# A change to a kernel

A Trainium2 kernel in Tile. Each change is traced through the code before it is run; then its result is given, and at the end why.

## The inputs

From the reference program:

~~~python
D_MODEL = 1024
BATCH = 1
SEQ = 128
DEPTH = 2
DEC_BATCH = 1
DEC_SEQ = 512
PAST_LEN = 128
GRID_W = 64
N_EVEN = (DEPTH + 1) // 2
N_ODD = DEPTH // 2
D_FF = 2816
N_MOD = 9
A_HEADS = 4
A_DK = 128
A_DV = 128
A_W = A_HEADS * A_DK
B_HEADS = 4
B_DK = 64
B_DV = 128
B_QK = B_HEADS * B_DK
B_V = B_HEADS * B_DV
GATE_RANK = 16
GLA_TAU = 16.0
CHUNK = 64
AB_SPLIT = (A_W, A_W, A_W, A_W, A_W, B_QK, B_QK, B_V, B_V, GATE_RANK, GATE_RANK)
AB_IN = sum(AB_SPLIT)
AB_OUT = A_W + B_V
C_HEADS = 16
C_KV_HEADS = 4
C_GROUPS = C_HEADS // C_KV_HEADS
C_HEAD_DIM = 64
C_Q = C_HEADS * C_HEAD_DIM
C_KV = C_KV_HEADS * C_HEAD_DIM
C_SPLIT = (C_Q, C_KV, C_KV)
C_IN = C_Q + 2 * C_KV
WINDOW = 128
BLOCK = 128
ROPE_AXIS_DIM = C_HEAD_DIM // 2
ROPE_FREQS = ROPE_AXIS_DIM // 2
ROPE_BASE = 10000.0
ALPHA = (2.0 * DEPTH) ** 0.25
BETA = (8.0 * DEPTH) ** -0.25
LN_EPS = 1e-5
RMS_EPS = 1e-6
NEG_BIG = -1e30
kernel_name = "hybrid_hgrn2_gla_swa_prefix_dit_step"
~~~

The reference program's inputs, by name, type and shape:

~~~text
x_prompt: float32 [1, 128, 1024]
x_sample: float32 [1, 512, 1024]
state_hgrn: float32 [1, 1, 2, 4, 128, 128]
state_gla: float32 [1, 1, 2, 4, 64, 128]
cache_k: float32 [1, 1, 128, 4, 64]
cache_v: float32 [1, 1, 128, 4, 64]
c: float32 [1, 1024]
c_ctx: float32 [1024]
w_mod: float32 [2, 1024, 9216]
b_mod: float32 [2, 9216]
ln_g: float32 [2, 3, 1024]
ln_b: float32 [2, 3, 1024]
ffn_w1: float32 [2, 2, 1024, 2816]
ffn_w3: float32 [2, 2, 1024, 2816]
ffn_w2: float32 [2, 2, 2816, 1024]
w_in_ab: float32 [1, 1024, 4128]
hgrn_lb: float32 [2, 2, 512]
gla_gate_up: float32 [1, 2, 16, 256]
gla_gate_b: float32 [1, 2, 256]
norm_a: float32 [1, 128]
norm_b: float32 [1, 128]
w_out_ab: float32 [1, 1024, 1024]
w_qkv_c: float32 [1, 1024, 1536]
sink_c: float32 [1, 16]
w_out_c: float32 [1, 1024, 1024]
~~~

## The kernel

This version passes the check below. Parts that the changes do not touch are left out, as marked.

~~~python
import math
from contextlib import ExitStack, nullcontext
import numpy as np
import concourse.bass as bass
import concourse.tile as tile
from concourse import mybir
from concourse._compat import with_exitstack
F32 = mybir.dt.float32
F32R = mybir.dt.float32r
BF16 = mybir.dt.bfloat16
U8 = mybir.dt.uint8
AF = mybir.ActivationFunctionType
ALU = mybir.AluOpType
AX = mybir.AxisListType
P = 128
D = 1024
KT = D // P
NTT = 5
NTOK = NTT * P
FF = 2816
FT = FF // P
ALPHA = 4.0 ** 0.25
LN_EPS = 1e-5
RMS_EPS = 1e-6
DOWN = {1: (0, 1), 3: (2,), 4: (3, 4), 6: (5, 6), 8: (7, 8), 10: (9, 10)}
DOWN_DIRECT = {4: (0, 1, 2, 3), 9: (4, 5, 6, 7, 8), 10: (9, 10)}
PLAIN = 2
HALF = NTOK // 2
NCH = NTOK // 64
@with_exitstack
def tile_backbone(ctx, tc, A):
    nc = tc.nc
    PS = bass.MemoryType.PSUM
    const = ctx.enter_context(tc.tile_pool(name="const", bufs=1))
    xp = ctx.enter_context(tc.tile_pool(name="xp", bufs=1))
    hp = ctx.enter_context(tc.tile_pool(name="hp", bufs=1))
    gp = ctx.enter_context(tc.tile_pool(name="gp", bufs=1))
    lnp = ctx.enter_context(tc.tile_pool(name="lnp", bufs=2))
    rawp = ctx.enter_context(tc.tile_pool(name="rawp", bufs=2))
    wp = ctx.enter_context(tc.tile_pool(name="wp", bufs=4))
    sm = ctx.enter_context(tc.tile_pool(name="sm", bufs=4))
    pst = ctx.enter_context(tc.tile_pool(name="pst", bufs=2, space=PS))
    def cload(name, shape, src, dt=F32):
        t = const.tile(shape, dt, name=name)
        nc.gpsimd.dma_start(t, src)
        return t
    self32 = lnp.tile([4, 2, P], F32, tag="hf", name="self32")
    nc.sync.dma_start(self32, A["sel"])
    ident = cload("ident", [P, P], A["ident"])
    x = [xp.tile([P, D], F32, name=f"x{t}") for t in range(NTT)]
    sel = const.tile([4, 2, P], F32R, name="sel")
    nc.scalar.copy(sel, self32)
    mhalf = const.tile([P, 8], F32, name="mhalf")
# ... lines 54 to 56 left out
    modc = [const.tile([P, 2, 72], F32, name=f"modc{l}") for l in range(2)]
    state = {}
    def after_pow(on=True):
        return tc.issue_after(state["pow"]) if on and "pow" in state else nullcontext()
    def pow_mhalf(dst, src, n):
        state["pow"] = nc.gpsimd.tensor_tensor(dst, src, mhalf[:, 0:n], op=ALU.pow).ins
    def split(raw, dst):
        nc.scalar.copy(dst[:, 0], raw)
        nc.vector.tensor_tensor(dst[:, 1], raw, dst[:, 0].bitcast(F32), op=ALU.subtract)
    def wunit(src, pool=None):
        raw = rawp.tile([P, D], F32, tag="raw", name="raw")
        nc.sync.dma_start(raw, src)
        w = (pool or wp).tile([P, 2, D], F32R, tag="w", name="w")
        split(raw, w)
        return w
    def mm3(out, lhi, llo, rhi, rlo, start, stop, **kw):
        nc.tensor.matmul(out, lhi, rhi, start=start, stop=False, **kw)
        nc.tensor.matmul(out, lhi, rlo, start=False, stop=False, **kw)
        nc.tensor.matmul(out, llo, rhi, start=False, stop=stop, **kw)
    hcur = {}
    def new_h():
        hcur["h"] = hp.tile([P, 2, KT, NTOK], F32R, tag="h", name="h")
    def mod_dot(l, ch, raw, cb, mp, vs=(0, 1)):
        for v in vs:
            j = mp.tile([P, D], BF16, tag="junk", name="junk")
            nc.vector.scalar_tensor_tensor(j, raw, 1.0, cb[v], op0=ALU.mult, op1=ALU.mult,
                                           accum_out=modc[l][:, v, ch:ch + 1])
    def mod_chunk(l, ch, cb, mp):
        raw = lnp.tile([P, D], F32, tag="hf", name="mraw")
        with after_pow():
            nc.sync.dma_start(raw, A["wmod"][l, ch])
        mod_dot(l, ch, raw, cb, mp)
    def mod_part_done(l, part):
        sl = slice(part * 8, part * 8 + 8)
        for v in range(2):
            nc.vector.tensor_tensor(modc[l][:, v, sl], modc[l][:, v, sl], bmod[:, l, sl], op=ALU.add)
    def gate_tile(l, part, half, pool=None):
        g = gp.tile([P, 2, D], F32, tag="gate", name="gate")
        gs = sm.tile([P, 8, 2, 2], F32R, tag="gs", name="gs", bufs=1)
        for v in range(2):
            col = modc[l][:, v, part * 8:part * 8 + 8]
            nc.scalar.copy(gs[:, :, v, 0], col)
            nc.vector.tensor_tensor(gs[:, :, v, 1], col, gs[:, :, v, 0].bitcast(F32), op=ALU.subtract)
        for q in range(2):
            if pool is None:
                row = lnp.tile([4, 512], F32R, tag="hf", name="grow")
            else:
                row = pool.tile([4, 512], F32R, tag="junk", name="grow")
            pt = pst.tile([4, 512], F32, tag="t", name="gpt")
            for i in range(4):
                nc.tensor.transpose(pt[:, i * P:(i + 1) * P],
                                    gs[:, q * 4 + i].rearrange("p a b -> p (a b)").bitcast(F32), ident)
            nc.scalar.copy(row, pt)
            for v in range(2):
                ps = pst.tile([P, 512], F32, tag="t", name="gps")
                nc.tensor.matmul(ps, sel[:, v], row, start=True, stop=True)
                nc.scalar.activation(g[:, v, q * 512:(q + 1) * 512], ps, AF.Copy, scale=0.5 if half else 1.0)
        return g
    abc = [const.tile([P, 2, 2, KT], F32, name=f"abc{i}") for i in range(2)]
    def affine_cols(i, l, part_shift, part_scale, ln):
        ab = abc[i]
        for v in range(2):
            s = modc[l][:, v, part_scale * 8:part_scale * 8 + 8]
            sh = modc[l][:, v, part_shift * 8:part_shift * 8 + 8]
            gcol, bcol = lncol[:, 0, ln], lncol[:, 1, ln]
            nc.vector.scalar_tensor_tensor(ab[:, v, 0], s, 1.0, gcol, op0=ALU.add, op1=ALU.mult)
            nc.vector.scalar_tensor_tensor(ab[:, v, 1], s, 1.0, bcol, op0=ALU.add, op1=ALU.mult)
            nc.vector.tensor_tensor(ab[:, v, 1], ab[:, v, 1], sh, op=ALU.add)
        return ab
    def to_hidden(t, src, ab, quarters=(0, 1)):
        v = 1 if t == 4 else 0
        h = hcur["h"]
        sl = slice(t * P, (t + 1) * P)
        hf = lnp.tile([P, KT, P], F32, tag="hf", name="hf")
        for q in quarters:
            ps = pst.tile([P, 4, P], F32, tag="t", name="trps")
# ... lines 133 to 146 left out
    def ln_rows(ln, pool, tag, bufs):
        rows = []
        for i in range(2):
            t = pool.tile([P, D], F32, tag=tag, name="lnbc", bufs=bufs)
            nc.gpsimd.dma_start(t, A["lnrow"][ln, i].unsqueeze(0).to_broadcast([P, D]))
            rows.append(t)
        return rows
    stats = {}
    def half_stats(t, dh):
        if t not in stats:
            stats[t] = sm.tile([P, 2, 6], F32, tag=f"bst{t}", name=f"bst{t}", bufs=1)
        nc.vector.bn_stats(stats[t][:, dh], x[t][:, dh * 512:(dh + 1) * 512])
    def layer_norm(t, ab, rows=None, out=None, hidden=True):
        xt = x[t]
        mv = sm.tile([P, 2], F32, tag="mv", name="mv")
        ve = sm.tile([P, 1], F32, tag="ve", name="ve")
        if t in stats:
            nc.vector.bn_aggr(mv, stats.pop(t))
            nc.vector.tensor_scalar(ve, mv[:, 1:2], LN_EPS, None, op0=ALU.add)
        else:
            nm = sm.tile([P, 1], F32, tag="nmr", name="nmr")
            j = rows[2].tile([P, D], BF16, tag="junk", name="junk")
            nc.scalar.activation(j, xt, AF.Copy, accum_out=mv[:, 0:1])
            nc.vector.tensor_scalar(nm, mv[:, 0:1], -1.0 / D, None, op0=ALU.mult)
            nc.vector.tensor_scalar(mv[:, 0:1], mv[:, 0:1], 1.0 / D, None, op0=ALU.mult)
            j = rows[2].tile([P, D], BF16, tag="junk", name="junk")
            nc.scalar.activation(j, xt, AF.Square, bias=nm, accum_out=mv[:, 1:2])
            nc.vector.tensor_scalar(ve, mv[:, 1:2], 1.0 / D, LN_EPS, op0=ALU.mult, op1=ALU.add)
        rs = sm.tile([P, 1], F32, tag="rs", name="rs")
        pow_mhalf(rs, ve, 1)
        if out is None:
            nm = sm.tile([P, 1], F32, tag="nmr", name="nmr")
            nc.vector.tensor_scalar(nm, mv[:, 0:1], rs, -1.0, op0=ALU.mult, op1=ALU.mult)
            for h in range(2):
                sl = slice(h * 512, h * 512 + 512)
                nc.scalar.activation(xt[:, sl], xt[:, sl], AF.Identity, bias=nm, scale=rs)
            if hidden:
                to_hidden(t, xt, ab)
            return
        for h in range(2):
            sl = slice(h * 512, h * 512 + 512)
            nc.vector.scalar_tensor_tensor(xt[:, sl], xt[:, sl], mv[:, 0:1], rows[0][:, sl],
                                           op0=ALU.subtract, op1=ALU.mult)
        for h in range(2):
            sl = slice(h * 512, h * 512 + 512)
            if t < 4:
                nc.scalar.activation(xt[:, sl], xt[:, sl], AF.Copy, scale=rs)
                nc.gpsimd.tensor_tensor(xt[:, sl], xt[:, sl], rows[1][:, sl], op=ALU.add)
            else:
                nc.vector.scalar_tensor_tensor(xt[:, sl], xt[:, sl], rs, rows[1][:, sl], op0=ALU.mult, op1=ALU.add)
            nc.sync.dma_start(out[:, sl], xt[:, sl])
    def ln_affine(ln):
        rows = {}
        def one(i, t):
            if i not in rows:
                rows[i] = lnp.tile([P, D], F32, tag="hf", name="lnbc")
                nc.sync.dma_start(rows[i], A["lnrow"][ln, i].unsqueeze(0).to_broadcast([P, D]))
            for h in range(2):
                sl = slice(h * 512, h * 512 + 512)
                nc.vector.tensor_tensor(x[t][:, sl], x[t][:, sl], rows[i][:, sl], op=(ALU.mult, ALU.add)[i])
        return [lambda i=i, t=t: one(i, t) for i in range(2) for t in range(NTT)]
    def fold(t, dh, ps, gate, first, last, eng=None):
        sl = slice(dh * 512, dh * 512 + 512)
        v = 1 if t == 4 else 0
        tmp = sm.tile([P, 512], F32, tag="ftmp", name="ftmp", bufs=2)
        state["dve"] = nc.vector.tensor_tensor(tmp, ps, gate[:, v, sl], op=ALU.mult).ins
        if first:
            nc.vector.scalar_tensor_tensor(x[t][:, sl], x[t][:, sl], ALPHA, tmp, op0=ALU.mult, op1=ALU.add)
        else:
            (eng or nc.vector).tensor_tensor(x[t][:, sl], x[t][:, sl], tmp, op=ALU.add)
        if last:
            half_stats(t, dh)
    def start(cp, gq, psu, raws, product):
        early = {(0, 4): 0, (1, 1): 1, (1, 2): 2}
        crow = lnp.tile([4, D], F32, tag="hf", name="crow")
        nc.sync.dma_start(crow, A["crow"])
        cc = sm.tile([P, KT, 2], F32, tag="cc", name="cc", bufs=1)
        nc.scalar.dma_start(cc, A["ccol"])
        flat = [wp.tile([P, 2, D], F32R, tag="w", name="wst").rearrange("p a b -> p (a b)") for _ in range(4)]
        flat += [gq.tile([P, 2 * 2 * NTOK], F32R, tag="g", name="gst")[:, :2 * D] for _ in range(4)]
# ... lines 227 to 241 left out
        for v in range(2):
            t = cp.tile([P, D], F32, tag="cb", name="cb", bufs=2)
            for q in range(2):
                ps = psu.tile([P, 512], F32, tag="u", name="cbps")
# ... lines 246 to 250 left out
        ab = abc[0]
        for q in range(2):
            ps = psu.tile([P, 512], F32, tag="u", name="mps")
# ... lines 254 to 259 left out
            row = lnp.tile([2, 512], F32, tag="hf", name="mrow")
            nc.scalar.copy(row, ps[0:2])
            pt = pst.tile([P, 4, 2], F32, tag="t", name="mpt")
# ... lines 263 to 276 left out
    lbr = const.tile([P, 2, 2, 4], F32, name="lbr")
    nc.gpsimd.dma_start(lbr, A["hgrn_lb"])
    lb = const.tile([P, 2, 2, 4], F32, name="lb")
    mx = sm.tile([P, 2, 4], F32, tag="lbm", name="lbm")
# ... lines 281 to 288 left out
    def ffn_direct(li, gate_spec, fillers, nxt, ln):
        with ExitStack() as c2:
            rawp2 = c2.enter_context(tc.tile_pool(name="rawp2", bufs=2))
            gq = c2.enter_context(tc.tile_pool(name="gq", bufs=6))
            et = c2.enter_context(tc.tile_pool(name="et", bufs=2))
            cp = c2.enter_context(tc.tile_pool(name="cp", bufs=1))
            psu = c2.enter_context(tc.tile_pool(name="psu", bufs=6, space=PS))
            cb = []
            for v in range(2 if li > 0 else 0):
                t = cp.tile([P, D], F32, tag="cb", name="cb", bufs=2)
# ... lines 299 to 304 left out
            def rawtile(src):
                count["raw"] += 1
                t = (rawp if count["raw"] % 4 in (1, 2) else rawp2).tile([P, D], F32, tag="raw", name="raw")
                nc.sync.dma_start(t, src)
                return t
            def first_raws(j):
                for i in range(2):
                    first[i, j] = rawtile(A["w13"][li, 0, i, j])
            def wsplit(raw, home=None):
                if home is None:
                    w = wp.tile([P, 2, D], F32R, tag="w", name="w")
                else:
                    w = home.tile([P, 2, 2, NTOK], F32R, tag="g", name="gw").rearrange("p a b c -> p (a b c)")
                    w = w[:, :2 * D].rearrange("p (a b) -> p a b", a=2)
                split(raw, w)
                return w
            NP = FT // 2
# ... lines 322 to 325 left out
            def step(n):
                at["n"] += n
                with tc.issue_after(state["dve"]):
                    while todo and (ntodo - len(todo)) * (3 * NP - 4 - late) < ntodo * at["n"]:
                        todo.pop(0)(cb, cp)
            def up(p, gt):
                ws, banks = {}, {}
                h = hcur["h"]
                def unit(i, j):
                    if (i, j) not in ws:
                        ws[i, j] = wsplit(first[i, j] if (p, li) == (0, 0) else rawtile(A["w13"][li, p, i, j]))
                    return ws[i, j]
                def part(g, i, j):
                    w = unit(i, j)
                    for m in range(2):
                        if j == 0:
                            banks[g, i, m] = psu.tile([P, 512], F32, tag="u", name="aps")
                        for k in range(4):
                            o = m * 512 + k * P
                            r = h[:, :, 4 * j + k, g * HALF:(g + 1) * HALF]
                            mm3(banks[g, i, m][:, :HALF], w[:, 0, o:o + P], w[:, 1, o:o + P], r[:, 0], r[:, 1],
                                j + k == 0, j == 1 and k == 3)
# ... lines 348 to 366 left out
                for n, (g, i) in enumerate(order):
                    for j in range(1 if n < early else 0, 2):
                        part(g, i, j)
                    v = et.tile([P, HALF], F32, tag="s", name="s")
# ... lines 371 to 378 left out
            def mms(bank, w, g, t, start, stop):
                for i in range(2):
                    o = i * 512
                    mm3(bank, g[:, 0, i, t * P:(t + 1) * P], g[:, 1, i, t * P:(t + 1) * P],
                        w[:, 0, o:o + 512], w[:, 1, o:o + 512], start and i == 0, stop and i == 1)
            def down(pairs, gs):
                n = len(pairs)
                for dh in range(2):
                    banks = [psu.tile([P, 512], F32, tag="u", name="bps") for _ in range(NTT)]
# ... lines 388 to 396 left out
            def down_last(pairs, gs):
# ... lines 398 to 404 left out
                for t in range(NTT):
                    for dh in range(2):
                        bank = psu.tile([P, 512], F32, tag="u", name="bps")
# ... lines 408 to 414 left out
            def product(n):
                if n == 0:
                    gts[0] = gq.tile([P, 2, 2, NTOK], F32R, tag="g", name="g")
                    ups[0] = up(0, gts[0])
                next(ups[0])
            if li == 0:
                cb = start(cp, gq, psu, first_raws, product)
            for p in range(NP):
                if p not in gts:
                    gts[p] = gq.tile([P, 2, 2, NTOK], F32R, tag="g", name="g")
# ... lines 425 to 435 left out
    def ffn_last(li, gate_spec, ln, outs):
        with ExitStack() as c2:
            rawp2 = c2.enter_context(tc.tile_pool(name="rawp2", bufs=2))
            tq = c2.enter_context(tc.tile_pool(name="tq", bufs=1))
            gq = c2.enter_context(tc.tile_pool(name="gq", bufs=2))
            et = c2.enter_context(tc.tile_pool(name="et", bufs=1))
            cp = c2.enter_context(tc.tile_pool(name="cp", bufs=1))
            psu = c2.enter_context(tc.tile_pool(name="psu", bufs=6, space=PS))
            count = {"raw": 0}
            def rawtile(src):
                count["raw"] += 1
                t = (rawp if count["raw"] % 4 in (1, 2) else rawp2).tile([P, D], F32, tag="raw", name="raw")
                nc.sync.dma_start(t, src)
                return t
            h = hcur["h"]
            tt = tq.tile([P, 6 * 4 * HALF], F32R, tag="t", name="tt").rearrange("p (j a k n) -> p j a k n", j=3, a=2, k=4)
            R = {"B11": h[:, :, 0:4, 0:HALF], "B21": h[:, :, 4:8, 0:HALF], "B22": h[:, :, 4:8, HALF:],
                 "T1": h[:, :, 0:4, HALF:], "T2": tt[:, 0], "T3": tt[:, 1], "T4": tt[:, 2]}
            def wsplit(raw):
                w = wp.tile([P, 2, D], F32R, tag="w", name="w")
                split(raw, w)
                return w
            def temp(tag="m"):
                return et.tile([P, HALF], F32, tag=tag, name=tag, bufs=4 if tag == "m" else 2)
# ... lines 460 to 463 left out
                    def terms(eng, a, *rest):
                        dst = temp()
                        for op, b in rest:
                            ins = eng.tensor_tensor(dst, a, b, op=op).ins
                            a = dst
                        return dst, ins
                    def fin(name, raw, eng):
                        hi = R[name][:, 0, k]
                        nc.scalar.copy(hi, raw)
                        eng.tensor_tensor(R[name][:, 1, k], raw, hi.bitcast(F32), op=sub)
# ... lines 474 to 482 left out
            def gsplit(gt, v, fi, j):
                sl = slice(j * HALF, (j + 1) * HALF)
                hi = gt[:, 0, fi, sl]
                nc.scalar.copy(hi, v)
                state["dve"] = nc.vector.tensor_tensor(gt[:, 1, fi, sl], v, hi.bitcast(F32), op=ALU.subtract).ins
            def plain(p, gt, extra):
# ... lines 489 to 493 left out
                def part(g, i, j):
                    w = ws[i, j]
                    for m in range(2):
                        if j == 0:
                            banks[g, i, m] = psu.tile([P, 512], F32, tag="u", name="aps")
                        for k in range(4):
                            o = m * 512 + k * P
                            r = h[:, :, 4 * j + k, g * HALF:(g + 1) * HALF]
                            mm3(banks[g, i, m][:, :HALF], w[:, 0, o:o + P], w[:, 1, o:o + P], r[:, 0], r[:, 1],
                                j + k == 0, j == 1 and k == 3)
# ... lines 504 to 514 left out
            def pair(p, gt, lead):
# ... lines 516 to 518 left out
                X, Y, Z = {}, {}, {}
                def comb(dst, a, b, op):
                    (nc.vector if lead else nc.gpsimd).tensor_tensor(dst, a, b, op=op)
                def prods(banks, w, name, start):
                    for m in range(2):
                        if start:
                            banks[m] = psu.tile([P, 512], F32, tag="u", name="aps")
                        r = R[name]
                        for k in range(4):
                            o = m * 512 + k * P
                            mm3(banks[m][:, :HALF], w[:, 0, o:o + P], w[:, 1, o:o + P], r[:, 0, k], r[:, 1, k],
                                start and k == 0, k == 3, skip_group_check=True)
                def add(dst, a, b, op=ALU.add):
                    nc.vector.tensor_tensor(dst, a, b, op=op)
                def hidden(a, b, i, j):
                    add(a, a, b, ALU.mult)
                    gsplit(gt, a, i, j)
                def m1_done():
                    for m in range(2):
                        nc.scalar.copy(m1[m], X[m][:, :HALF])
                def m5_done():
                    for m in range(2):
                        add(wv[m], m1[m], Z[m][:, :HALF])
                def c11():
                    v = temp("s")
                    nc.scalar.activation(v, X[0][:, :HALF], AF.Silu)
                    hidden(v, X[1][:, :HALF], 0, 0)
                def m6_done():
                    for m in range(2):
                        add(u2[m], Y[m][:, :HALF], m1[m])
                def summed(v, banks, i, j):
                    for m in range(2):
                        add(v[m], v[m], banks[m][:, :HALF])
                        if m == 0:
                            nc.scalar.activation(v[0], v[0], AF.Silu)
                    hidden(v[0], v[1], i, j)
# ... lines 555 to 591 left out
            NP = FT // 2
            def down(pairs, gs):
# ... lines 594 to 600 left out
                def part(t, dh, s):
                    if s == 0:
                        banks[t, dh] = psu.tile([P, 512], F32, tag="u", name="bps")
                    w, g = us[dh][s], gs[s]
                    for i in range(2):
                        o = i * 512
                        mm3(banks[t, dh], g[:, 0, i, t * P:(t + 1) * P], g[:, 1, i, t * P:(t + 1) * P],
                            w[:, 0, o:o + 512], w[:, 1, o:o + 512], s + i == 0, s == n - 1 and i == 1)
# ... lines 609 to 624 left out
            for p in range(NP):
                gts[p] = gt = gq.tile([P, 2, 2, NTOK], F32R, tag="g", name="g")
                if p < PLAIN:
                    if p == 0:
                        aff = ln_affine(ln - 1)
                    plain(p, gt, {(0, 1, 0): aff[:3], (0, 1, 1): aff[3:5], (1, 0, 0): aff[5:8], (1, 0, 1): aff[8:]})
                    if p == 1:
                        gates.append(gate_tile(*gate_spec, True, cp))
# ... lines 633 to 638 left out
    def mods(l, parts):
        fl = []
        for p in parts:
            for ch in range(8):
                def f(cb, cp, l=l, p=p, ch=ch):
                    mod_chunk(l, p * 8 + ch, cb, cp)
                    if ch == 7:
                        mod_part_done(l, p)
                fl.append(f)
        return fl
    def out_proj(src, ots, gate, first, psp, tag, last=False, ab=None, home=None):
        us = {kt: wunit(src[kt], home if i < 2 else None) for i, kt in enumerate(ots)}
        for t in range(NTT):
            sl = slice(t * P, (t + 1) * P)
            for dh in range(2):
                ps = psp.tile([P, 512], F32, tag=tag, name="ops")
                for i, (kt, (hi, lo)) in enumerate(ots.items()):
                    mm3(ps, hi[:, sl], lo[:, sl], us[kt][:, 0, dh * 512:dh * 512 + 512],
                        us[kt][:, 1, dh * 512:dh * 512 + 512], i == 0, i == len(ots) - 1)
                fold(t, dh, ps, gate, first, last)
            if last:
                layer_norm(t, ab)
    def proj_fm(w, psp, tag, evac, groups=(0, 1)):
        h = hcur["h"]
        for g in groups:
            sl = slice(g * HALF, (g + 1) * HALF)
            ps = psp.tile([P, 512], F32, tag=tag, name="pps")
            for k in range(KT):
                mm3(ps[:, :HALF], w[:, 0, k * P:(k + 1) * P], w[:, 1, k * P:(k + 1) * P],
                    h[:, 0, k, sl], h[:, 1, k, sl], k == 0, k == KT - 1)
            evac(ps[:, :HALF], g * HALF, HALF)
    def proj_tm(ws, psp, tag, evac, tiles=range(NTT)):
        h = hcur["h"]
        for t in tiles:
            ps = psp.tile([P, 512], F32, tag=tag, name="pps")
            for k in range(KT):
                w = ws[k // 4]
                o = (k % 4) * 256
                mm3(ps[:, :256], h[:, 0, k, t * P:(t + 1) * P], h[:, 1, k, t * P:(t + 1) * P],
                    w[:, 0, o:o + 256], w[:, 1, o:o + 256], k == 0, k == KT - 1)
            evac(ps[:, :256], t)
    def mixer_ab(nxt, ln):
        with ExitStack() as c2:
            c1 = c2.enter_context(tc.tile_pool(name="mc1", bufs=1))
            tp = c2.enter_context(tc.tile_pool(name="mtp", bufs=1))
            vsp = c2.enter_context(tc.tile_pool(name="vsp", bufs=1))
            c3 = c2.enter_context(ExitStack())
            ep = c3.enter_context(tc.tile_pool(name="mep", bufs=1))
            psp = c2.enter_context(tc.tile_pool(name="psp", bufs=2, space=PS))
            psc = c2.enter_context(tc.tile_pool(name="psc", bufs=2, space=PS))
            pso = c2.enter_context(tc.tile_pool(name="pso", bufs=2, space=PS))
            masks, ats = [], []
            rsm = c1.tile([P, NTOK + 64], BF16, name="rsm")
            nrm = c1.tile([P, 2], F32, name="nrm")
            gub = c1.tile([P, 2, 2], F32, name="gub")
            def setup():
                with after_pow():
                    setup_tiles()
            def setup_tiles():
                nc.gpsimd.memset(rsm, 1.0)
                nc.gpsimd.memset(rsm.rearrange("p (c t) -> p c t", t=64)[:, :, 0:1], 0.0)
                for d in range(2):
                    m = c1.tile([P, 512], U8, name=f"mk{d}")
                    mf = lnp.tile([P, 512], F32, tag="hf", name="mf")
# ... lines 703 to 705 left out
                for d in range(2):
                    a = c1.tile([P, 512], F32, name=f"ats{d}")
# ... lines 708 to 711 left out
            def scan_unit(q, k, la, d, scale):
# ... lines 713 to 720 left out
                qd = tp.tile([P, NTOK], F32, tag="qd", name="qd", bufs=4)
                nc.scalar.activation(qd, la, AF.Exp, scale=scale)
                nc.vector.tensor_tensor(qd, qd, q, op=ALU.mult)
                ki = ep.tile([P, NTOK], F32, tag="ki", name="ki", bufs=2)
                nc.scalar.activation(ki, la, AF.Exp, scale=-scale)
                nc.vector.tensor_tensor(ki, ki, k, op=ALU.mult)
                eb = tp.tile([P, NCH], F32, tag="eb", name="eb", bufs=4)
                nc.scalar.activation(eb, bv[:, :, last], AF.Exp, scale=scale)
                ku = ep.tile([P, NTOK], F32, tag="ku", name="ku", bufs=1)
# ... lines 730 to 733 left out
                kt = ep.tile([P, NTT, P], F32, tag="kt", name="kt", bufs=3)
                for q4, n in ((0, 4), (4, 1)):
                    ps = pst.tile([P, 4, P], F32, tag="t", name="kps")
# ... lines 737 to 741 left out
            def intra(units, r0, rn, v, h, t0, n):
                for d in range(2):
                    qd, ki = units[d][0], units[d][1]
                    ps = psc.tile([P, 4, P], F32, tag="c", name="atps")
# ... lines 746 to 751 left out
                att = tp.tile([P, 4, P], F32, tag="att", name="att", bufs=2)
                nc.vector.tensor_tensor(att[:, :n].rearrange("p a b -> p (a b)"),
                                        ats[0][:, :n * P], ats[1][:, :n * P], op=ALU.add)
                o = pso.tile([P, 4, P], F32, tag="o", name="o")
# ... lines 756 to 759 left out
            def chain(order, d, S, heads, unit, done):
# ... lines 761 to 763 left out
                for par in range(2):
                    cs = [c for c in upd_chunks if c % 2 == par]
                    ps = psc.tile([P, 4, P], F32, tag="c", name="ups")
# ... lines 767 to 773 left out
                for c in order:
                    states[c] = S
                    if c in upd:
                        Sn = tp.tile([P, P], F32, tag="S", name="Sn", bufs=11)
# ... lines 778 to 781 left out
                        S = Sn
                if done is not None:
                    done(d, S)
                return states
            def inter(order, states, heads, unit, outs, t0):
                for c in order[::-1]:
                    if states[c] is None:
                        continue
                    for (r0, rn, h, v), o in zip(heads, outs):
                        p0 = (c % 2) * 64
                        nc.tensor.matmul(o[p0:p0 + 64, c // 2 - t0], unit[0][r0:r0 + rn, c * 64:c * 64 + 64],
                                         states[c][r0:r0 + rn], start=False, stop=False, skip_group_check=True)
            def finish(o, t0, n, h, sg, w, hi, lo):
                sq = tp.tile([P, 4, P], F32, tag="att", name="sq", bufs=2)
                nc.scalar.activation(sq[:, :n], o[:, :n], AF.Square)
                ss = sm.tile([P, 4], F32, tag="ss", name="ss")
                nc.vector.tensor_reduce(ss[:, :n], sq[:, :n], op=ALU.add, axis=AX.X)
                nc.vector.tensor_scalar(ss[:, :n], ss[:, :n], 1.0 / P, RMS_EPS, op0=ALU.mult, op1=ALU.add)
                rs = sm.tile([P, 4], F32, tag="rs4", name="rs4")
                pow_mhalf(rs[:, :n], ss[:, :n], n)
                on = tp.tile([P, 4, P], F32, tag="att", name="on", bufs=2)
                nc.vector.tensor_tensor(on[:, :n], o[:, :n], rs[:, :n].unsqueeze(2).to_broadcast([P, n, P]),
                                        op=ALU.mult)
                nc.vector.tensor_tensor(on[:, :n], on[:, :n], sg[:, t0:t0 + n, h * P:(h + 1) * P], op=ALU.mult)
                tps = pst.tile([P, 4, P], F32, tag="t", name="otps")
                for i in range(n):
                    nc.tensor.transpose(tps[:, i], on[:, i], ident)
                sl = slice(t0 * P, (t0 + n) * P)
                src = tps[:, :n].rearrange("p a b -> p (a b)")
                nc.scalar.activation(hi[:, sl], src, AF.Copy, scale=w)
                nc.vector.scalar_tensor_tensor(lo[:, sl], src, w, hi[:, sl].bitcast(F32), op0=ALU.mult,
                                               op1=ALU.subtract)
            aff = ln_affine(ln - 1)
            samp = [list(range(8)), list(range(7, -1, -1))]
            prom = [[8, 9], [9, 8]]
            vsl, sgl = {}, {}
            ots = {}
            un = {}
            opened = {}
            st0 = {}
            keep = {}
            def silu(dst, ps):
                nc.scalar.activation(dst, ps, AF.Abs)
                nc.scalar.activation(dst, dst, AF.Exp, scale=-1.0)
                nc.scalar.activation(dst, dst, AF.Ln, bias=1.0)
                nc.vector.scalar_tensor_tensor(dst, ps, 0.0, dst, op0=ALU.min, op1=ALU.subtract)
                nc.scalar.activation(dst, dst, AF.Exp)
                nc.vector.tensor_tensor(dst, dst, ps, op=ALU.mult)
            def V(pi):
                v = vsl[pi] = vsp.tile([P, NTT, 256], F32, tag="vv", name="v", bufs=3)
                ws = [wunit(A["win_tm"][pi * 4 + i]) for i in range(2)]
                def value_evac(ps, t):
                    if pi < 2:
                        silu(v[:, t], ps)
                    else:
                        nc.scalar.copy(v[:, t], ps)
                    if pi == 1:
                        aff[5 + t]()
                proj_tm(ws, psp, "p", value_evac)
            def SG(pi):
                sg = sgl[pi] = vsp.tile([P, NTT, 256], F32, tag="vv", name="sg", bufs=3)
                ws = [wunit(A["win_tm"][pi * 4 + 2 + i]) for i in range(2)]
                def gate_evac(ps, t):
                    silu(sg[:, t], ps)
                    if pi == 0:
                        aff[t]()
                proj_tm(ws, psp, "p", gate_evac)
            def PA(h):
                s0 = tp.tile([P, 2, P], F32, tag="s0", name="s0", bufs=2)
                nc.gpsimd.dma_start(s0, A["state_hgrn"][:, h].rearrange("s p e -> p s e"))
                st0[h] = s0
                ks, las, fs, mns, todo = [], [], [], [], []
                for d in range(2):
                    w = wunit(A["win_fm"][h * 3 + d])
                    f = tp.tile([P, NTOK], F32, tag="f", name="f", bufs=2)
                    mn = ep.tile([P, NTOK], F32, tag="ku" if d == 0 else "q", name="mn", bufs=1)
                    def ev(ps, o, n, f=f, mn=mn):
                        nc.scalar.activation(f[:, o:o + n], ps, AF.Abs)
                        nc.vector.tensor_scalar(mn[:, o:o + n], ps, 0.0, None, op0=ALU.min)
                    if h == 0:
                        proj_fm(w, psp, "p", ev, (0,))
                        todo.append((w, ev))
                    else:
                        proj_fm(w, psp, "p", ev)
                    fs.append(f)
                    mns.append(mn)
                for w, ev in todo:
                    proj_fm(w, psp, "p", ev, (1,))
                if h == 0:
                    setup()
                for d in range(2):
                    f = fs[d]
                    nc.scalar.activation(f, f, AF.Exp, scale=-1.0)
                    nc.scalar.activation(f, f, AF.Ln, bias=1.0)
                    nc.vector.tensor_tensor(f, mns[d], f, op=ALU.subtract)
                    nc.scalar.activation(f, f, AF.Exp)
                    nc.vector.tensor_scalar(f, f, lb[:, 1, d, h:h + 1], lb[:, 0, d, h:h + 1],
                                            op0=ALU.mult, op1=ALU.add)
                    k = tp.tile([P, NTOK], F32, tag="k", name="k", bufs=2)
                    nc.scalar.activation(k, f, AF.Identity, scale=-1.0, bias=1.0)
                    ks.append(k)
                    las.append(f)
                w = wunit(A["win_fm"][h * 3 + 2])
                q = ep.tile([P, NTOK], F32, tag="q", name="q", bufs=1)
                proj_fm(w, psp, "p", lambda ps, o, n: nc.scalar.copy(q[:, o:o + n], ps))
                for d in range(2):
                    nc.scalar.activation(las[d], las[d], AF.Ln)
                un[h] = [scan_unit(q, ks[d], las[d], d, 1.0) for d in range(2)]
            def PB(pj):
                s0 = tp.tile([P, 2, P], F32, tag="s0", name="s0", bufs=2)
# ... lines 892 to 895 left out
                gup = ep.tile([P, 2, P], F32, tag="gup", name="gup", bufs=1)
                nc.gpsimd.dma_start(gup, A["gate_up"][:, :, pj * P:(pj + 1) * P].rearrange("s p n -> p s n"))
                if pj == 0:
                    w = wunit(A["win_fm"][16])
                    keep["bz"] = lnp.tile([P, NTOK], F32, tag="hf", name="bz")
                    proj_fm(w, psp, "p", lambda ps, o, n: nc.scalar.copy(keep["bz"][:, o:o + n], ps))
                las, mns = [], []
                for d in range(2):
                    la = tp.tile([P, NTOK], F32, tag="f", name="la", bufs=2)
                    mn = ep.tile([P, NTOK], F32, tag="ku" if d == 0 else "q", name="mn", bufs=1)
                    for g in range(2):
                        sl = slice(g * HALF, (g + 1) * HALF)
                        ps = psp.tile([P, 512], F32, tag="p", name="lps")
# ... lines 909 to 921 left out
                k = tp.tile([P, NTOK], F32, tag="k", name="k", bufs=2)
                proj_fm(w, psp, "p", lambda ps, o, n: nc.scalar.copy(k[:, o:o + n], ps))
                w = wunit(A["win_fm"][12 + pj * 2])
                q = ep.tile([P, NTOK], F32, tag="q", name="q", bufs=1)
                proj_fm(w, psp, "p", lambda ps, o, n: nc.scalar.activation(q[:, o:o + n], ps, AF.Copy, scale=0.125))
                un[4 + pj] = [scan_unit(q, k, las[d], d, 1.0 / 16.0) for d in range(2)]
            def heads_of(u):
                if u < 4:
                    return [(0, P, u % 2, vsl[u // 2])]
                return [(0, 64, 0, vsl[u - 2]), (64, 64, 1, vsl[u - 2])]
            def saver(u):
                def save(d, S):
                    if u < 4:
                        nc.gpsimd.dma_start(A["new_hgrn"][d, u], S)
                    else:
                        o = 2 * (u - 4)
                        nc.gpsimd.dma_start(A["new_gla"][d, o:o + 2].rearrange("h p e -> (h p) e"), S)
                return save
            def C(u, sample):
                t0, n, order = (0, 4, samp) if sample else (4, 1, prom)
                heads = heads_of(u)
                outs = [intra(un[u], r0, rn, v, h, t0, n) for (r0, rn, h, v) in heads]
                states = [chain(order[d], d, st0[u][:, d] if sample else None, heads, un[u][d],
                                None if sample else saver(u)) for d in range(2)]
                for d in range(2):
                    inter(order[d], states[d], heads, un[u][d], outs, t0)
                opened[u, sample] = outs
            def F(u, sample):
                pi = u // 2 if u < 4 else u - 2
                t0, n = (0, 4) if sample else (4, 1)
                if pi not in ots:
                    ots[pi] = {}
                    tags = ("f", "k", "f", "k") if pi == 3 else ("ot",) * 4
                    for h in range(2):
                        ots[pi][2 * pi + h] = [tp.tile([P, NTOK], F32R, tag=tags[2 * h + i], name="ot",
                                                       bufs=2 if pi == 3 else 4) for i in range(2)]
                for (r0, rn, h, v), o in zip(heads_of(u), opened.pop((u, sample))):
                    finish(o, t0, n, h, sgl[pi], nrm[:, pi // 2:pi // 2 + 1], *ots[pi][2 * pi + h])
            def DD(pi):
                out_proj(A["wout_ab"], ots[pi], keep["gate"], pi == 0, psp, "p")
            def CF(u, sample):
                C(u, sample)
                F(u, sample)
            PA(0)
            keep["gate"] = gate_tile(0, 5, False)
            V(0)
            C(0, True)
            SG(0)
            F(0, True)
            CF(0, False)
            PA(1)
            C(1, True)
            V(1)
            F(1, True)
            CF(1, False)
            PA(2)
            DD(0)
            C(2, True)
            SG(1)
            F(2, True)
            CF(2, False)
            PA(3)
            C(3, True)
            V(2)
            F(3, True)
            CF(3, False)
            PB(0)
            DD(1)
            C(4, True)
            SG(2)
            F(4, True)
            CF(4, False)
            PB(1)
            V(3)
            C(5, True)
            SG(3)
            F(5, True)
            CF(5, False)
            ab = affine_cols(*nxt)
            new_h()
            c3.close()
            home = c3.enter_context(tc.tile_pool(name="wlast", bufs=2))
            out_proj(A["wout_ab"], {**ots[2], **ots[3]}, keep["gate"], False, psp, "p", True, ab, home)
    def mixer_c(nxt, ln):
        with ExitStack() as c2:
            c1 = c2.enter_context(tc.tile_pool(name="cc1", bufs=1))
            tp = c2.enter_context(tc.tile_pool(name="ctp", bufs=1))
            psu = c2.enter_context(tc.tile_pool(name="psu", bufs=6, space=PS))
            tab = c1.tile([P, 2, 4, 64], F32, name="tab")
            nc.gpsimd.dma_start(tab, A["rope"])
            mkl = tp.tile([P, 2, P], F32, tag="qst", name="mkl", bufs=1)
            nc.gpsimd.dma_start(mkl, A["mask_c"])
            mk = c1.tile([P, 2, P], BF16, name="mk")
            nc.vector.tensor_copy(mk, mkl)
            idb = c1.tile([P, P], BF16, name="idb")
            nc.vector.tensor_copy(idb, ident)
            idr = c1.tile([P, P], F32R, name="idr")
            nc.vector.tensor_copy(idr, ident)
            snk = c1.tile([P, 2, 16], F32, name="snk")
            nc.gpsimd.dma_start(snk[:, 0], A["sink"].unsqueeze(0).to_broadcast([P, 16]))
            nc.vector.tensor_scalar(snk[:, 1], snk[:, 0], -1.0, None, op0=ALU.mult)
            kS = c1.tile([P, 4, 2, 6, P], F32R, name="kS")
            vt = c1.tile([P, 6, 256], F32, name="vt")
            POS = {0: 0, 1: 1, 2: 2, "c": 3, 3: 4, "p": 5}
            def rope(dst, ps, t):
                cos = tab[:, 0, t:t + 1].to_broadcast([P, 4, 64])
                nc.vector.tensor_tensor(dst, ps, cos, op=ALU.mult)
                tmp = tp.tile([P, 4, 64], F32, tag="rt", name="rt", bufs=2)
                s5 = ps.rearrange("p h (a z f) -> p h a z f", a=2, z=2)
                d5 = tmp.rearrange("p h (a z f) -> p h a z f", a=2, z=2)
                sn = tab[:, 1, t].rearrange("p (a z f) -> p a z f", a=2, z=2)
                for z in range(2):
                    nc.vector.tensor_tensor(d5[:, :, :, z], s5[:, :, :, 1 - z],
                                            sn[:, :, z].unsqueeze(1).to_broadcast([P, 4, 2, 16]), op=ALU.mult)
                nc.vector.tensor_tensor(dst, dst, tmp, op=ALU.add)
            def keys(kr, pos):
                ks = tp.tile([P, 4, 2, P], F32R, tag="pr", name="kst", bufs=2)
                nc.scalar.copy(ks[:, :, 0, 0:64], kr)
                nc.scalar.copy(ks[:, :, 1, 64:128], kr)
                nc.vector.tensor_tensor(ks[:, :, 0, 64:128], kr, ks[:, :, 0, 0:64].bitcast(F32), op=ALU.subtract)
                nc.scalar.copy(ks[:, :, 1, 0:64], ks[:, :, 0, 64:128].bitcast(F32))
                for q in range(2):
                    ps = pst.tile([P, 4, P], F32R, tag="t", name="ktp")
                    for i in range(4):
                        nc.tensor.transpose(ps[:, i], ks[:, q * 2 + i // 2, i % 2], idr)
                    nc.scalar.copy(kS[:, q * 2:q * 2 + 2, :, pos],
                                   ps.rearrange("p (a b) e -> p a b e", a=2))
            kc = tp.tile([P, 4, 64], F32, tag="kr", name="kc", bufs=2)
# ... lines 1050 to 1053 left out
            def k_evac(ps, t):
                kr = tp.tile([P, 4, 64], F32, tag="kr", name="kr", bufs=2)
                pv = ps.rearrange("p (h e) -> p h e", h=4)
                aff[t]()
                if t < 4:
                    rope(kr, pv, t)
                    keys(kr, POS[t])
                else:
                    nc.scalar.copy(kr, pv)
                    nc.gpsimd.dma_start(A["new_k"], kr)
                    keys(kr, POS["p"])
            def v_evac(ps, t):
                nc.scalar.copy(vt[:, t], ps)
                aff[5 + t]()
                if t == 4:
                    nc.gpsimd.dma_start(A["new_v"].rearrange("p h e -> p (h e)"), vt[:, 4])
# ... lines 1070 to 1076 left out
            def stage_a(u):
# ... lines 1078 to 1081 left out
                ps = psu.tile([P, 512], F32, tag="u", name="qps")
# ... lines 1083 to 1088 left out
                qr = tp.tile([P, 4, 64], F32, tag="qr", name="qr", bufs=1)
# ... lines 1090 to 1093 left out
                qs = tp.tile([P, 4, P], F32R, tag="qst", name="qst", bufs=1)
# ... lines 1095 to 1097 left out
            def stage_a2(u):
                qs = qsts.pop(u)
                tps = pst.tile([P, 4, P], F32R, tag="t", name="qtp")
                for i in range(4):
                    nc.tensor.transpose(tps[:, i], qs[:, i], idr)
                qSs[u] = tp.tile([P, 4, P], F32R, tag="qS", name="qS", bufs=3)
                nc.scalar.copy(qSs[u], tps)
            def stage_b(u, e):
                j, t = divmod(u, NTT)
                blks = blocks[t]
                W = len(blks) * P
# ... lines 1109 to 1115 left out
                pr = tp.tile([P, 2, 512], F32, tag="pr", name="pr", bufs=2)
                prs[u, e] = pr
                mx = sm.tile([P, 2], F32, tag="mx", name="mx")
                banks = []
                for i in range(2):
                    ps = psu.tile([P, 512], F32, tag="u", name="sps")
# ... lines 1122 to 1137 left out
                nm = sm.tile([P, 2], F32, tag="nm", name="nm")
                nc.vector.scalar_tensor_tensor(nm, mx, -0.125, nsk, op0=ALU.mult, op1=ALU.min)
                es = sm.tile([P, 2], F32, tag="es", name="es")
                nc.vector.tensor_tensor(es, psk, nm, op=ALU.add)
                nc.scalar.activation(es, es, AF.Exp)
                rsum = sm.tile([P, 2], F32, tag="rsum", name="rsum")
# ... lines 1144 to 1150 left out
            def stage_c(u, e):
                nb = len(blocks[u % NTT])
                pr = prs.pop((u, e))
                pT = tp.tile([P, 4, 2, P], F32, tag="pT", name="pT", bufs=3)
                for i in range(2):
                    tps = psu.tile([P, 4, P], F32, tag="u", name="ptp")
                    for c in range(nb):
                        nc.tensor.transpose(tps[:, c], pr[:, i, c * P:(c + 1) * P], ident)
                    nc.scalar.copy(pT[:, :nb, i], tps[:, :nb])
                pTu[u, e] = pT
            def stage_c2(u):
# ... lines 1162 to 1165 left out
                po = psu.tile([P, 512], F32, tag="u", name="po")
# ... lines 1167 to 1172 left out
                ot = tp.tile([P, 2, 2, P], F32R, tag="ot", name="ot", bufs=2)
# ... lines 1174 to 1176 left out
            def stage_d(u):
# ... lines 1178 to 1184 left out
                for dh in range(2):
                    ps = psu.tile([P, 512], F32, tag="u", name="ops")
# ... lines 1187 to 1192 left out
            NU = 4 * NTT
            for s in range(-3, NU + 2):
                if s == -1:
                    keep["gate"] = gate_tile(1, 5, False)
# ... lines 1197 to 1221 left out
_OUTS = [("y_prompt", (128, 1024)), ("y_sample", (512, 1024)), ("new_hgrn", (2, 4, 128, 128)),
         ("new_gla", (2, 4, 64, 128)), ("new_k", (128, 4, 64)), ("new_v", (128, 4, 64))]
def _layout(i):
# ... lines 1225 to 1243 left out
    def fm(c0, n=P):
        u = np.zeros((D, P), np.float32)
        u[:, :n] = w[:, c0:c0 + n]
        return u.reshape(KT, P, P).transpose(1, 0, 2).reshape(P, D)
    def tm(m, c0):
        u = m[:, c0:c0 + 256].reshape(2, 4, P, 256).transpose(0, 2, 1, 3).reshape(2, P, D)
        return [u[0], u[1]]
# ... lines 1251 to 1285 left out
    same = (m // 64) == (l // 64)
    a["mask_fb"] = f(np.stack([np.tile(same & (m <= l), (1, 4)), np.tile(same & (m >= l), (1, 4))]))
    lo = np.where(l >= m, 0.0, -1e30)
    hi = np.where(l <= m, 0.0, -1e30)
# ... lines 1290 to 1298 left out
def kernel(**inputs):
# ... lines 1300 to 1303 left out
    A = {}
    for name, arr in _layout({k: np.asarray(v) for k, v in inputs.items()}).items():
        arrays[f"in_{name}"] = arr
        A[name] = nc.dram_tensor(f"in_{name}", arr.shape, mybir.dt.from_np(arr.dtype), kind="ExternalInput").ap()
    for name, shape in _OUTS:
        A[name] = nc.dram_tensor(f"out_{name}", shape, F32, kind="ExternalOutput").ap()
# ... lines 1310 to 1317 left out
~~~

## The check

Each version is built for the chip and then run in the instruction-level simulator with its race detector on. The run must end, and the outputs must be finite and agree with the reference within bounds. A version can fail by a data race, a semaphore race, a deadlock, NaN or inf, wrong values, a read of memory that it has not written, or a refusal by the build. The simulator fills memory that was never written with NaN and refuses most reads of bytes that still belong to an earlier tile. Tile gives a tile its slot at its first write; tiles of one tag take their slots in the order in which the code first writes them, while other ready work may be reordered; a deadlock over slots is found when the kernel is built. The race detector takes semaphore waits and drains, with what follows from them, as order. Queue order serves between TensorE's matmuls and transposes, except in the row-tile case below; on another engine it does not order a compute instruction's write after an earlier compute instruction's read, whatever the distance. It also counts as data races, when nothing orders them, two engines on one PSUM bank and 32-partition quadrant, reads included; two matmuls from different row tiles of one tiling mode into one bank and quadrant; and two Pool instructions in which different Q7 cores both read or both write the same 16 partitions, the cores being counted from each operand's start partition. A wait on an engine's compute instruction covers its earlier compute instructions. Most reads of SBUF or PSUM bytes last written under another tensor's name are refused, padding included.

## Change 1, to the kernel above

~~~diff
--- before.py
+++ after.py
@@ -646,17 +646,33 @@
                         mod_part_done(l, p)
                 fl.append(f)
         return fl
-    def out_proj(src, ots, gate, first, psp, tag, last=False, ab=None, home=None):
-        us = {kt: wunit(src[kt], home if i < 2 else None) for i, kt in enumerate(ots)}
-        for t in range(NTT):
+    def out_proj(src, blocks, gate, first, psp, tag, last=False, ab=None, home=None, opened=(), ready=()):
+        us = {kt: wunit(src[kt], home if i < 2 else None) for i, kt in enumerate(ready)}
+        order = [(t, dh) for t in range(NTT) for dh in range(2)]
+        banks = {}
+        def part(t, dh, kts, ots, start, stop):
+            if start:
+                p, g = opened[len(banks)] if len(banks) < len(opened) else (psp, tag)
+                banks[t, dh] = p.tile([P, 512], F32, tag=g, name="ops")
             sl = slice(t * P, (t + 1) * P)
-            for dh in range(2):
-                ps = psp.tile([P, 512], F32, tag=tag, name="ops")
-                for i, (kt, (hi, lo)) in enumerate(ots.items()):
-                    mm3(ps, hi[:, sl], lo[:, sl], us[kt][:, 0, dh * 512:dh * 512 + 512],
-                        us[kt][:, 1, dh * 512:dh * 512 + 512], i == 0, i == len(ots) - 1)
-                fold(t, dh, ps, gate, first, last)
-            if last:
+            for i, kt in enumerate(kts):
+                hi, lo = ots[kt]
+                mm3(banks[t, dh], hi[:, sl], lo[:, sl], us[kt][:, 0, dh * 512:dh * 512 + 512],
+                    us[kt][:, 1, dh * 512:dh * 512 + 512], start and i == 0, stop and i == len(kts) - 1)
+        for t, dh in order[:len(opened)]:
+            part(t, dh, list(ready), ready, True, False)
+        yield
+        if last:
+            ab = ab()
+            new_h()
+        ots = blocks()
+        for kt in ots:
+            if kt not in us:
+                us[kt] = wunit(src[kt])
+        for i, (t, dh) in enumerate(order):
+            part(t, dh, [kt for kt in ots if i >= len(opened) or kt not in ready], ots, i >= len(opened), True)
+            fold(t, dh, banks[t, dh], gate, first, last)
+            if last and dh == 1:
                 layer_norm(t, ab)
     def proj_fm(w, psp, tag, evac, groups=(0, 1)):
         h = hcur["h"]
@@ -826,25 +842,25 @@
                 nc.scalar.activation(dst, dst, AF.Ln, bias=1.0)
                 nc.vector.scalar_tensor_tensor(dst, ps, 0.0, dst, op0=ALU.min, op1=ALU.subtract)
                 nc.scalar.activation(dst, dst, AF.Exp)
-                nc.vector.tensor_tensor(dst, dst, ps, op=ALU.mult)
+                return nc.vector.tensor_tensor(dst, dst, ps, op=ALU.mult).ins
             def V(pi):
                 v = vsl[pi] = vsp.tile([P, NTT, 256], F32, tag="vv", name="v", bufs=3)
                 ws = [wunit(A["win_tm"][pi * 4 + i]) for i in range(2)]
                 def value_evac(ps, t):
-                    if pi < 2:
-                        silu(v[:, t], ps)
-                    else:
+                    if pi >= 2:
                         nc.scalar.copy(v[:, t], ps)
-                    if pi == 1:
-                        aff[5 + t]()
+                        return
+                    with tc.issue_after(silu(v[:, t], ps)):
+                        if pi == 1:
+                            aff[5 + t]()
                 proj_tm(ws, psp, "p", value_evac)
             def SG(pi):
                 sg = sgl[pi] = vsp.tile([P, NTT, 256], F32, tag="vv", name="sg", bufs=3)
                 ws = [wunit(A["win_tm"][pi * 4 + 2 + i]) for i in range(2)]
                 def gate_evac(ps, t):
-                    silu(sg[:, t], ps)
-                    if pi == 0:
-                        aff[t]()
+                    with tc.issue_after(silu(sg[:, t], ps)):
+                        if pi == 0:
+                            aff[t]()
                 proj_tm(ws, psp, "p", gate_evac)
             def PA(h):
                 s0 = tp.tile([P, 2, P], F32, tag="s0", name="s0", bufs=2)
@@ -958,15 +974,16 @@
                 for (r0, rn, h, v), o in zip(heads_of(u), opened.pop((u, sample))):
                     finish(o, t0, n, h, sgl[pi], nrm[:, pi // 2:pi // 2 + 1], *ots[pi][2 * pi + h])
             def DD(pi):
-                out_proj(A["wout_ab"], ots[pi], keep["gate"], pi == 0, psp, "p")
+                for _ in out_proj(A["wout_ab"], lambda: ots[pi], keep["gate"], pi == 0, psp, "p"):
+                    pass
             def CF(u, sample):
                 C(u, sample)
                 F(u, sample)
             PA(0)
             keep["gate"] = gate_tile(0, 5, False)
             V(0)
+            SG(0)
             C(0, True)
-            SG(0)
             F(0, True)
             CF(0, False)
             PA(1)
@@ -995,13 +1012,16 @@
             V(3)
             C(5, True)
             SG(3)
-            F(5, True)
-            CF(5, False)
-            ab = affine_cols(*nxt)
-            new_h()
+            C(5, False)
             c3.close()
             home = c3.enter_context(tc.tile_pool(name="wlast", bufs=2))
-            out_proj(A["wout_ab"], {**ots[2], **ots[3]}, keep["gate"], False, psp, "p", True, ab, home)
+            last = out_proj(A["wout_ab"], lambda: {**ots[2], **ots[3]}, keep["gate"], False, psp, "p", True,
+                            lambda: affine_cols(*nxt), home, [(psp, "p"), (psp, "p"), (psc, "c"), (psc, "c")], ots[2])
+            next(last)
+            F(5, True)
+            F(5, False)
+            for _ in last:
+                pass
     def mixer_c(nxt, ln):
         with ExitStack() as c2:
             c1 = c2.enter_context(tc.tile_pool(name="cc1", bufs=1))
~~~

### Trace

1. Hunks in order.
   - `out_proj` becomes a generator. It takes `blocks` (a callable), `opened` (pool and tag pairs) and `ready`. Matmul groups may be started before the `yield` and finished after it. It touches PSUM tags "p" and "c", weight tag "w" in `home` and `wp`, `new_h`, and `affine_cols`.
   - `silu` returns its last Vector instruction; `V` and `SG` put `aff[...]` under `tc.issue_after`.
   - `DD` drains the generator.
   - `SG(0)` moves ahead of `C(0, True)`.
   - The tail becomes `C(5, True)`, `SG(3)`, `C(5, False)`, `c3.close()`, `home`, first half of the last projection, `F(5, True)`, `F(5, False)`, rest of the projection. Tags: "o" (pso), "att", "t", "p", "c".

2. Generator in `DD(0)`. `ready=()` gives `us = {}`, and `order[:0]` is empty, so nothing is emitted before `yield`. After it, `ots = blocks()` gives keys 0 and 1, two `wunit` calls on `wp` (bufs 4). Trip i=0 is (0,0): `len(banks)=0`, `len(opened)=0`, hence `(psp, "p")`; start at kt 0, stop at kt 1. The last trip is i=9, (4,1). `for _ in ...: pass` resumes after the yield, so the folds are emitted. This matches the old body.

3. Generator in the tail. `ots[2]` exists when the call is written, since `F(4, True)` creates it with keys 4 and 5. Both weights go to `home` (bufs 2). Trips (0,0), (0,1), (1,0), (1,1) take psp, psp, psc, psc. `part(..., True, False)` issues start at kt 4 and no stop. After the yield, for i<4 the keys filtered are 6 and 7 with start False and stop True at 7; for i≥4 all four keys run with start True. Is any accumulation group broken? Each opened group owns a whole bank, so no other start clears its bits; the Trainium skill's PSUM page says a first matmul clears the bits of the whole bank by quadrant, and no other matmul writes those four banks meanwhile: `finish` transposes into `pst`. This closes.

4. Banks: pst 2 + psp 2 + psc 2 + pso 2 = 8. Trip i=4 takes psp again, and needs the (0,0) bank released by its fold, which is written earlier (i=0). `F(5, ...)` takes neither "p" nor "c". No cycle through those tags.

5. `issue_after` in `gate_evac` and `value_evac`. For `aff[t]` the Vector `tensor_tensor` on `x[t]` gets an edge from the preceding Vector multiply in the same evacuation. The edge runs forward in written order. The row DMA in `one` is on sync, a different engine from `silu`'s last instruction, so it gets no edge. In `V(0)` and in `SG` for pi≥1 the block is empty. This closes.

6. `SG(0)` before `C(0, True)`. Tag "vv" has bufs 3; at that point v0 and sg0 hold two. `F(0, True)` reads `sgl[0]` written earlier. Closes.

7. `c3.close()` before `F(5, ...)`. Pool `ep` holds ki, ku, kt, q and gup; `finish` uses `tp`, `sm`, `pst`, and `sg` from `vsp`. `C(5, False)`, the last reader of ki and kt, is written before the close. Closes.

8. The reordering of `C(5, False)` ahead of `F(5, True)`. `heads_of(5)` returns two heads, so each `C(5, ...)` calls `intra` twice. Each call takes `o = pso.tile([P, 4, P], F32, tag="o", name="o")`, with `pso` at bufs=2.
   - `C(5, True)`: o_a and o_b fill both slots. They are kept in `opened[5, True]` and their last readers are `finish` in `F(5, True)`: the Square into `sq`, and the multiply into `on`.
   - `C(5, False)`: o_c and o_d need those two slots. So the first write of o_c waits until `finish` has read o_a.
   Before the change `F(5, True)` stood ahead of `C(5, False)`, so the slots came free first. Now the release is written later. Does that alone hang? Ready work may be reordered, so `F(5, True)` may be scheduled while o_c waits, provided nothing it needs is behind o_c.

9. What `finish` needs. `sq = tp.tile([P, 4, P], F32, tag="att", name="sq", bufs=2)` and `on` are on tag "att", the same tag as `att = tp.tile([P, 4, P], F32, tag="att", name="att", bufs=2)` in `intra`. Order of first writes on "att" now:
   - att_a, att_b (`C(5, True)`), released once their matmuls into o_a and o_b run;
   - att_c, att_d (`C(5, False)`), written by the Vector add of `ats[0]` and `ats[1]`, whose inputs come through psc, not pso;
   - sq for head 0 of `F(5, True)`, then on, and so forth.
   With bufs=2, att_c and att_d occupy both slots, and sq must come after them in tag order. sq can be written only when att_c is released.

10. Who releases att_c? Its consumer is the attention-times-value product into o_c; those lines (756 to 759) are left out, but `att` leaves `intra` by no other name, and `o` is what it returns. That product writes o_c, which waits for the slot of o_a or o_b. Those wait for `finish`, whose first read of o_a is `nc.scalar.activation(sq[:, :n], o[:, :n], AF.Square)`, and this writes sq. The chain is: sq waits for att_c's slot, att_c waits for its matmul into o_c, o_c waits for o_a's slot, o_a waits for the Square into sq. The cycle is closed and has no timing in it.

11. Could another slot break it? Tag "att" has no third buffer, and the "o" tag has exactly two. The earlier tail steps do not meet this: `C(0, True)` and its peers for u<4 have one head, and for u=4 `F(4, True)` still precedes `CF(4, False)`. Only u=5 has four `o` tiles open together.

12. Weighing. Flags, weights, the early banks and the moved `SG(0)` all closed. The slot cycle over "o" and "att" is met on every schedule and does not depend on data. The forecast is a deadlock, detected as the slots are assigned during the build, before any output is compared.

Verdict before the run: it deadlocks (chance of passing: 4 in 100).

### Result

The version deadlocked.

~~~text
DeadlockException: Deadlock detected!
Tile o_8399 (needed by I-8400, InstMatmult from kernel.py::773) is waiting for a slot of tag 'o' (without tag= or offset=, a tile's tag is its name) of pool 'pso' (bufs=2); all of that tag's slots are held by o_8109, o_8128.
Tile sq_8483 (needed by I-8484, InstActivation from kernel.py::812) is waiting for a slot of tag 'att' of pool 'mtp' (bufs=2); all of that tag's slots are held by att_8397, att_8407.
Tile ops_8670 (needed by I-8671, InstMatmult from kernel.py::73) is waiting for a slot of tag 'p' of pool 'psp' (bufs=2); all of that tag's slots are held by ops_8451, ops_8458.
Tile raw_9415 (needed by I-9416, InstDMACopy from kernel.py::308) is waiting for a slot of tag 'raw' (without tag= or offset=, a tile's tag is its name) of pool 'rawp' (bufs=2); all of that tag's slots are held by raw_9144, raw_9175.
If the tiles on a line above must be live at the same time, raise bufs= for their tag or give some of them another tag.
  line 1330, in kernel: with tile.TileContext(nc, schedule_with_timeline_sim=True) as tc:
~~~

## Trying a fix

Steps 8 to 10 found it: `o_8399` is o_c, held off by `o_8109` and `o_8128`; `sq_8483` waits behind `att_8397` and `att_8407`. All 8 banks are taken, so u=5's blocks must open one at a time; finishing the short one first keeps the early groups before `F(5, True)`.

~~~diff
--- before.py
+++ after.py
@@ -1011,7 +1011,8 @@
             PB(1)
             V(3)
+            C(5, False)
+            SG(3)
+            F(5, False)
             C(5, True)
-            SG(3)
-            C(5, False)
             c3.close()
             home = c3.enter_context(tc.tile_pool(name="wlast", bufs=2))
@@ -1020,5 +1021,4 @@
             next(last)
             F(5, True)
-            F(5, False)
             for _ in last:
                 pass
~~~

`F(5, False)` now releases both "o" slots and its "att" tiles before `C(5, True)` asks for them, and at most two `o` tiles are open. `C(5, True)` is still the last reader of `ep` before `c3.close()`. The new risk is that `ots[3]` takes "f" and "k" slots before `C(5, True)`; those tiles are likely dead after `scan_unit`. The waits on "p" and "raw" look like consequences of the cycle, though a second fault could hide behind them. Chance of passing: 85 in 100.

The patched version passed the check.

The run confirms that the order ends the deadlock and that the "p" and "raw" waits hid no second fault; the patched version was not run on a chip. The patch cures the fault and gives up writing the early groups ahead of `F(5, False)`. "must open one at a time" is too strong: a larger bufs on "att", space permitting, would also break the cycle. "still" is wrong: in change 1 the last reader of `ep` was `C(5, False)`, and `C(5, True)` is the last only in the patch. The "f"/"k" remark guessed at left-out lines.

## Why change 1 failed

The rule is the check's: tiles of one tag get their slots in the order in which the code first writes them, and other ready work can be reordered only where no slot is in the way. Before the change `F(5, True)` stood ahead of `C(5, False)`, so `finish` had its scratch and freed the older `o` tiles before the next block asked for either tag. The "p" and "raw" lines of the message were consequences.

On a chip. The build stops while the instructions are being ordered, so no program exists and nothing reaches a chip.

The trace in hindsight. Steps 8 to 10 decided it. Step 10 rested on the left-out product lines of `intra`; the message supports it, since the waiting `o` tile is needed by an InstMatmult while both "att" slots are held. Step 4's finding that "p" and "c" form no cycle of their own fits the message, and the patched version keeps all four early banks, two on each tag. The moved `SG(0)` and the `issue_after` edges also stand in the patched version, though no run tested them alone.

To carry over. When a change writes a second producer such as `C(5, False)` before the consumer of the first, count the live tiles of every tag the two share: here the consumer's own scratch, `sq` on "att", queued behind producer tiles that were waiting for the consumer to free "o".
